# A change to a kernel

A Trainium2 kernel in raw Bass. Each change is traced through the code before it is run; then its result is given, and at the end why.

## The inputs

From the reference program:

~~~python
D_MODEL = 1024
BATCH = 1
SEQ = 256
DEPTH = 1
MEM_LEN = 256
MLA_NOPE = 128
MLA_ROPE = 64
MLA_V = 128
MLA_HEADS = D_MODEL // MLA_V
MLA_KV_RANK = 256
GLA_HEADS = 4
GLA_DK = D_MODEL // 2 // GLA_HEADS
GLA_DV = D_MODEL // GLA_HEADS
GLA_GATE_RANK = 16
GLA_GATE_NORMALIZER = 16.0
GLA_CHUNK = 64
MEM_HEADS = 4
MEM_DQK = 64
MEM_DV = D_MODEL // MEM_HEADS
N_BRANCHES = 3
D_FF = 4 * D_MODEL
ATTN_BLOCK = 128
ROPE_THETA = 10000.0
EPS = 1e-6
IN_SPLITS = (
    MLA_HEADS * (MLA_NOPE + MLA_ROPE),
    MLA_KV_RANK,
    MLA_ROPE,
    GLA_HEADS * GLA_DK,
    GLA_HEADS * GLA_DK,
    GLA_HEADS * GLA_DV,
    GLA_GATE_RANK,
    GLA_HEADS * GLA_DV,
    MEM_HEADS * MEM_DQK,
    N_BRANCHES * D_MODEL,
)
D_IN = sum(IN_SPLITS)
SSM_WIDTH = D_MODEL
SSM_GROUP = 16
SSM_GROUPS = SSM_WIDTH // SSM_GROUP
SSM_STATE = 64
SSM_CHUNK = 128
DT_MIN = 1e-3
DT_MAX = 1e-1
HEAD_DIM = 64
HEADS_PER_GROUP = D_MODEL // 128
DILATED_GROUPS = ((128, 1), (512, 4), (2048, 16))
def setup_inputs(seed=0):
    out = dict(first_inputs(seed))
    for name, value in second_inputs(seed + 1).items():
        if name != "x":
            out[name + "_2"] = value
    return out
def setup_inputs(seed=0):
    import zlib
    import numpy as np
    out = dict(_drawn_inputs(seed))
    spreads = {}
    factors = {'g_mix': 4.056,
     'b_gate': 8.0,
     'g_ckv': 8.0,
     'g_q_nope': 8.0,
     'g_k_nope': 8.0,
     'g_q_rope': 8.0,
     'g_k_rope': 8.0,
     'b_gla_gate': 8.0,
     'g_gla_out': 8.0,
     'g_mem': 8.0,
     'g_q_mem': 8.0,
     'g_k_mem': 8.0,
     'g_ffn': 3.342,
     'norm_w_2': 8.0,
     'lam_re_2': 64.0,
     'lam_im_2': 64.0,
     'log_dt_2': 64.0,
     'b_re_2': 64.0,
     'b_im_2': 64.0,
     'c_re_2': 64.0,
     'c_im_2': 64.0,
     'q_norm_w_2': 8.0,
     'k_norm_w_2': 8.0}
    for name, (base, spread) in spreads.items():
        noise = np.random.default_rng([zlib.crc32(name.encode()), seed]).standard_normal(out[name].shape)
        drawn = base * np.exp(spread * noise) if base else spread * noise
        out[name] = __import__('jax').numpy.asarray(drawn.astype(out[name].dtype))
    for name, factor in factors.items():
        out[name] = (out[name] * factor).astype(out[name].dtype)
    return out
~~~

## The kernel

This version passes the check below. Parts that the changes do not touch are left out, as marked.

~~~python
from contextlib import ExitStack
import concourse.bass as bass
from concourse import mybir
import numpy as np
F32 = mybir.dt.float32
I32 = mybir.dt.int32
ACT = mybir.ActivationFunctionType
ALU = mybir.AluOpType
AX = mybir.AxisListType
P = 128
SEQ = 256
TT = SEQ // P
DM = 1024
KD = DM // P
EPS = 1e-6
MH, NOPE, ROPE, DV = 8, 128, 64, 128
QW = NOPE + ROPE
# ... lines 18 to 30 left out
SG, SP_, SN = 64, 16, 64
ST = SG // 2
# ... lines 33 to 60 left out
T_LANE = 40
T_C = T_LANE + 6
# ... lines 63 to 65 left out
UP = 3
# ... lines 67 to 97 left out
JOBS = jobs_table()
# ... lines 99 to 122 left out
SEMAPHORES = {
# ... lines 124 to 136 left out
    "x_rows": "normalised tiles of x", "mem_rows": "normalised tiles of the memory", "ckv_rows": "tiles of the latent",
# ... lines 138 to 148 left out
    "y_rows": "a tile's half of the gated sum", "residual": "a tile's half of x with a branch's output added",
# ... lines 150 to 153 left out
    "ab_ready": "halves of the step times B", "mixer_out": "gated linear attention's output, normalised", "c_zero": "GpSimd: C zeroed",
    "c_ready": "quarters of C times f", "ca_ready": "halves of that times the step",
    "m0_ready": "TensorE: B times C, by group", "m0_taken": "that product out of PSUM",
# ... lines 157 to 165 left out
def taken(name):
    own = {"wo0": ("residual", 3), "wo1": ("residual", 4),
           "gate2": ("gate_in", 3), "gate3": ("gate_in", 4)}
    for i, g in enumerate(GROUPS):
        own[g + "a"], own[g + "b"] = ("first_out", i + 1), ("last_out", i + 1)
    if name in own:
        return own[name]
    by_dve = name in BY_DVE
    return ("taken_dve" if by_dve else "taken_act",
            sum(o not in own and (o in BY_DVE) == by_dve for o in OUTS[:OUTS.index(name) + 1]))
# ... lines 176 to 179 left out
def build(nc, d, out):
    with ExitStack() as ctx:
# ... lines 182 to 184 left out
        def sem(name):
            return sems[name]
# ... lines 187 to 192 left out
        hT = sb("hT", [P, KD, SEQ])
        xres = sb("xres", [P, TT, DM])
        st = sb("stats", [P, 400])
        gains = sb("gains", [P, sum(w for _, w in GAINS)])
        rope = sb("rope", [P, 2, TT, 40])
# ... lines 198 to 204 stand in the diff
            gain[name] = gains[:, at:at + w]
            at += w
        def col(name, i=0, n=1):
            a = COLS[name][0] + i
            return pcol[:, a:a + n]
        class Place:
            def __init__(self, at=0):
                self.at = at
            def __call__(self, n):
                a = self.at
                self.at += n
                assert self.at <= AR, self.at
# ... lines 217 to 220 left out
        q_tok = a1(3072)
        vg, mq_tok, mk_tok = q_tok[:, 0:2048], q_tok[:, 2048:2560], q_tok[:, 2560:3072]
# ... lines 223 to 227 left out
        knT = a1(2048); o_mem = knT
# ... lines 229 to 248 left out
        sum_rows = [knT, mem_tok, mem_tok]
        a2 = Place()
        cs = a2(ST * 2 * CH)
        hup = a2(8192)
        m0 = a2(256)
        lane = a2(12 * ST)
        cc = a2(4096)
        bt = a2(4096); c_turned = bt[:, 0:2048]
        work_at = a2.at
        xn2 = a2(2048)
        bexp = a2(4096)
        a2(2048)
        cnat, bnat, srow, tmp_c = arena[:, 4096:6144], arena[:, 13312:14336], arena[:, 6144:7680], arena[:, 2048:4096]
        up_t3, up_t2, up_rows = cs[:, 0:2048], cs[:, 2048:4096], cs[:, 4096:6144]
        up_q1, up_q5, up_z, up_v = (cs[:, 6144 + 512 * i:6656 + 512 * i] for i in range(4))
        mixed = Place(work_at)
        wmix = [[mixed(1024) for _ in range(3)] for _ in range(2)]
# ... lines 266 to 271 stand in the diff
        zs = a3(2048); xn3 = zs
        za = a3(1024)
        vd = a3(3072)
        assert a3.at <= ST * 2 * CH + 8192
# ... lines 276 to 278 left out
        hst = arena[:, work_at:work_at + 8 * 512]
# ... lines 280 to 287 left out
        assert a4.at <= ST * 2 * CH
# ... lines 289 to 292 left out
        lam = {}
        for i, name in enumerate(("cos", "sin", "mag", "fre", "fim", "ere", "eim", "sq", "sq2", "are", "aim", "mag2")):
            lam[name] = lane[:, 32 * i:32 * i + 32]
        pair = [ctx.enter_context(nc.psum_tensor(f"pair{i}", [P, 1024], F32)) for i in range(2)]
        bank = {k: [ctx.enter_context(nc.psum_tensor(f"{k}{i}", [P, 512], F32)) for i in range(2)]
                for k in ("turned", "score")}
        m0_bank = bank["score"][0]
        first, second = (pair[OUTS.index(f"g{UP + 3}{x}") % 2] for x in "ab")
        product = {1: bank["turned"][0][:, :], 2: first[:, 0:512], 3: first[:, 512:1024], 4: bank["score"][1][:, :], 5: second[:, 0:512],
                   6: second[:, 512:1024], 7: bank["score"][0][:, :]}
        def quarters(g):
            r = hup[:, 1024 * g:1024 * g + 1024].rearrange("p (k t) -> p k t", t=SEQ)
# ... lines 305 to 311 left out
        def group(i):
# ... lines 313 to 316 left out
            t2, t3 = (x.rearrange("p (k n) -> p k n", n=512) for x in ((sum_t2, sum_t3) if i < UP else (up_t2, up_t3)))
            rows = sum_rows[i] if i < UP else up_rows
            s1, s3, s2, s4 = (rows[:, 512 * n:512 * n + 512].rearrange("p (k t) -> p k t", t=P) for n in range(4))
            a11, a12, a21, a22 = (hT[:, k:k + 4, P * t:P * t + P] for t in range(2) for k in (0, 4))
            return h, (a11, a12, a21, a22), (b11, b12, b21, b22), (s1, s2, s3, s4), (t2, t3)
        def temporaries(i):
            return (copied_q1, copied_q5, sum_z, sum_v) if i < UP else (up_q1, up_q5, up_z, up_v)
        def quarter_of_hidden(i, n):
            t, g = n // 2, 2 * (i - UP) + n % 2
            return hup[:, 1024 * g:1024 * g + 1024].rearrange("p (k t) -> p k t", t=SEQ)[:, :, P * t:P * t + P]
        block = ctx.enter_context(nc.Block())
        @block.sync
        def _(sp):
# ... lines 330 to 333 left out
            sp.dma_start(xres[:, 0, :], d["x"][0, 0:P, :]).then_inc(sem("x_in0"), 16)
            sp.dma_start(xres[:, 1, :], d["x"][0, P:2 * P, :]).then_inc(sem("x_in1"), 16)
            rows_of(list(COLS)[4:])
            for n, j in enumerate(STREAMED):
                name, _, w, r0, rows, c0, cols = JOBS[j]
# ... lines 339 to 351 left out
            for t in range(TT):
                for i in range(2):
                    sp.wait_ge(sem("result"), 2 * t + i + 1)
                    sp.dma_start(out[0, P * t:P * t + P, 512 * i:512 * i + 512],
                                 xres[:, t, 512 * i:512 * i + 512]).then_inc(sem("stored"), 16)
            sp.wait_ge(sem("stored"), 64)
        @block.gpsimd
        def _(pool):
            count = [0]
            def link(ins):
                count[0] += 1
                ins.then_inc(sem("pool_step"), 1)
                pool.wait_ge(sem("pool_step"), count[0])
# ... lines 365 to 376 left out
            for n, i in enumerate(GATES):
                if n >= 2:
                    pool.wait_ge(sem("taken_dve"), taken(f"gate{GATES[n - 2]}")[1])
# ... lines 380 to 382 left out
            bx = bexp.rearrange("p (i j s c) -> p i j s c", i=2, j=ST, s=2)
# ... lines 384 to 390 left out
            pool.dma_start(srow[0:ST, 0:128], d["lam_re_2"][0].rearrange("(j a) n -> j (a n)", a=2)).then_inc(sem("ssm_in"), 16)
            pool.dma_start(srow[0:ST, 128:256], d["lam_im_2"][0].rearrange("(j a) n -> j (a n)", a=2)).then_inc(sem("ssm_in"), 16)
            pool.dma_start(srow[0:ST, 256:258], d["log_dt_2"][0:1, :].rearrange("o (j a) -> (o j) a", a=2)).then_inc(sem("ssm_in"), 16)
            pool.memset(cc, 0.0).then_inc(sem("c_zero"), 1)
# ... lines 395 to 403 left out
        def _(act):
            n_turn, count, squared = [0], [0], {}
            def link(ins):
                count[0] += 1
                ins.then_inc(sem("act_step"), 1)
                act.wait_ge(sem("act_step"), count[0])
# ... lines 410 to 412 left out
            def take(name, dst, func=ACT.Copy, scale=1.0, cols=512):
# ... lines 414 to 416 left out
                ins.then_inc(sem("taken_act"), 1)
            def turned(dst, n, scale=None, rows=P):
# ... lines 419 to 422 left out
                if scale is None:
                    act.activation(dst, src, ACT.Copy).then_inc(sem("turned_taken"), 1)
                else:
# ... lines 426 to 428 left out
                    ins.then_inc(sem("turned_taken"), 1)
# ... lines 430 to 433 left out
            def row_norm(t, src, lo, name, sink):
                act.activation(sink, src, ACT.Square, accum_out=st[:, 280 + lo // 2 + t:281 + lo // 2 + t]).then_inc(sem(name + "_ss"), 1)
                squared[name] = squared.get(name, 0) + 1
                act.wait_ge(sem(name + "_ss"), squared[name])
            def turned_rows(t, dst, gain_name=None):
                for g in range(2):
# ... lines 440 to 449 left out
                    ins.then_inc(sem("turned_taken"), 1)
# ... lines 451 to 456 left out
            def group_first(i, dst, scale=1.0):
# ... lines 458 to 461 left out
                act.activation(dst, src, ACT.Relu if i >= UP else ACT.Copy, scale=scale).then_inc(sem("group_act"), 1)
# ... lines 463 to 478 left out
            act.wait_ge(sem("turned_taken"), 1)
# ... lines 480 to 498 left out
            act.activation(aT[0:GR, :], p[0:GR, 0:SEQ], ACT.Copy).then_inc(sem("taken_act"), 1)
# ... lines 500 to 505 left out
            act.wait_ge(sem("taken_dve"), taken("gg")[1])
# ... lines 507 to 524 left out
            def exps(tag, n, parts):
                act.wait_ge(sem(tag + "_scores"), n + 1)
                for k, (a, w, t) in enumerate(parts):
# ... lines 528 to 535 left out
            for h in range(MH + 2):
# ... lines 537 to 543 left out
                if 1 <= h <= MH:
                    turned(softT[:, 512 * ((h - 1) % 2):512 * ((h - 1) % 2) + 384], 384)
                if h < MH:
# ... lines 547 to 555 left out
            def gate_sigmoid(n, half=None):
                g = gate_buf[:, 1024 * (n % 2):1024 * (n % 2) + 1024]
                if half is not None:
                    act.wait_ge(sem("gate_in"), 2 * half + n - 3)
                    g = g[:, 512 * half:512 * half + 512]
                else:
                    act.wait_ge(sem("taken_dve"), taken(f"gate{GATES[n]}")[1])
# ... lines 563 to 583 left out
            R = srow[0:ST, :].rearrange("p (k n) -> p k n", n=128)
            act.wait_ge(sem("ssm_in"), 16 * 9)
            act.activation(srow[0:ST, 258:260], srow[0:ST, 256:258], ACT.Exp).then_inc(sem("dt_ready"), 1)
            act.wait_ge(sem("theta"), 1)
            link(act.activation(R[:, 3, :], R[:, 3, :], ACT.Exp))
# ... lines 589 to 599 stand in the diff
            group_copy(UP, 1)
            for k in range(2, 4):
                turned(c_turned[:, 512 * k:512 * k + 512], 512)
            turned_rows(1, hT, "g_ffn")
            group_copy(UP, 5)
            square_first(UP)
            square_rest(UP)
            for i in range(UP + 1, UP + 4):
                group_copy(i, 1)
                group_copy(i, 5)
                if i == UP + 1:
# ... lines 611 to 614 left out
            for t in range(TT):
                act.wait_ge(sem("residual"), 2 * TT + 2 * t + 2)
                row_norm(t, xres[:, t, :], 0, "x", uT[:, 0:1024])
                turned_rows(t, hT, "norm_w_2")
            for i in range(2):
# ... lines 620 to 624 left out
                ins.then_inc(sem("taken_act"), 1)
# ... lines 626 to 628 left out
            for i in range(2):
# ... lines 630 to 636 left out
                ins.then_inc(sem("taken_act"), 1)
# ... lines 638 to 643 left out
            ins.then_inc(sem("taken_act"), 1)
            for n in range(6):
# ... lines 646 to 657 left out
                ins.then_inc(sem("taken_act"), 1)
# ... lines 659 to 680 left out
        def _(dve):
            count, n_score, own = [0], [0], {}
            def link(ins):
                count[0] += 1
                ins.then_inc(sem("dve_step"), 1)
                dve.wait_ge(sem("dve_step"), count[0])
            def step(ins):
                count[0] += 1
                ins.then_inc(sem("dve_step"), 1)
            def mark(ins, name):
                own[name] = own.get(name, 0) + 1
                ins.then_inc(sem(name), 1)
                dve.wait_ge(sem(name), own[name])
# ... lines 694 to 701 left out
            def tt(o, a, b, op):
                return dve.tensor_tensor(o, a, b, op)
            def bc(x, shape):
                return x.to_broadcast(shape)
# ... lines 706 to 714 left out
            def row_norm(t, src, dst, lo, name):
                own[name + "_s"] = own.get(name + "_s", 0) + 1
                dve.wait_ge(sem(name + "_ss"), own[name + "_s"])
                a = lo + 2 * t
                mean(st[:, a:a + 1], st[:, 280 + lo // 2 + t:281 + lo // 2 + t], DM)
                inverse_root(a, 1)
                mark(dve.tensor_scalar(dst, src, st[:, a + 1:a + 2], None, ALU.mult), name + "_rows")
# ... lines 722 to 755 left out
            def group_z(i):
                _, q5, z, _ = temporaries(i)
# ... lines 758 to 766 left out
            def group_middle(i, c12, c22):
                h = group(i)[0]
                q1, _, z, v = temporaries(i)
                dve.wait_ge(sem("group_product"), product_at(i, 6))
                dve.wait_ge(sem("group_act"), 3 * i + 3)
                link(tt(v, h[2], q1, ALU.subtract))
                mark(tt(c12, blocks(h[3], c12), blocks(v, c12), ALU.add), "first_out")
                mark(tt(c22, blocks(z, c22), blocks(v, c22), ALU.add), "second_out")
            def group_last(i, c21):
                dve.wait_ge(sem("group_product"), product_at(i, 4))
                mark(tt(c21, blocks(group(i)[0][4], c21), blocks(temporaries(i)[3], c21), ALU.subtract), "last_out")
            mark(dve.memset(st[:, 399:400], 1.0), "one_ready")
            for t in range(TT):
                row_norm(t, xres[:, t, :], xn1[:, DM * t:DM * t + DM], 0, "x")
            dve.wait_ge(sem("turned_taken"), 5)
            group_rows(0)
            group_t1(0)
            for t in range(TT):
                row_norm(t, mem_tok[:, DM * t:DM * t + DM], mem_tok[:, DM * t:DM * t + DM], 4, "mem")
# ... lines 786 to 795 left out
            dve.wait_ge(sem("turned_taken"), 9)
# ... lines 797 to 802 left out
            dve.wait_ge(sem("taken_act"), taken("ckv")[1])
            ck = ckv.rearrange("p (t c) -> p t c", c=RANK + ROPE)
            for t in range(TT):
                link(tt(qdec[:, 0:320], ck[:, t, :], ck[:, t, :], ALU.mult))
                link(dve.tensor_reduce(st[:, 284 + t:285 + t], qdec[:, 0:RANK], AX.X, ALU.add))
                link(dve.tensor_reduce(st[:, 286 + t:287 + t], qdec[:, RANK:RANK + ROPE], AX.X, ALU.add))
# ... lines 809 to 815 left out
            link(tt(kr, kr, bc(gain["g_k_rope"].unsqueeze(1), [P, TT, ROPE]), ALU.mult))
# ... lines 817 to 821 left out
            step(tt(tmp[0], x1, cos_a, ALU.mult))
            step(tt(tmp[1], x2, sin_a, ALU.mult))
            step(tt(tmp[2], x1, sin_a, ALU.mult))
            link(tt(tmp[3], x2, cos_a, ALU.mult))
            for i in range(2):
                link(tt(kp[:, :, 64 * i:64 * i + 32], tmp[0], tmp[1], ALU.subtract))
                mark(tt(kp[:, :, 64 * i + 32:64 * i + 64], tmp[2], tmp[3], ALU.add), "kpe_rows")
            qt3 = q_tok.rearrange("p (t c) -> p t c", c=MH * QW)
            group_t3(1)
            group_t2(1)
            group_z(1)
# ... lines 833 to 838 stand in the diff
                ins = tt(b4[:, 2 * i:2 * i + 2, :], p[:, 512 * i:512 * i + 512].rearrange("p (h s) -> p h s", s=SEQ),
                         bc(col("b_gla_gate", 2 * i, 2).unsqueeze(2), [P, 2, SEQ]), ALU.add)
            mark(ins, "taken_dve")
            dve.wait_ge(sem("gate_ln"), 1)
            link(dve.scalar_tensor_tensor(dec, bT, 0.0, dec, ALU.min, ALU.subtract))
# ... lines 844 to 856 stand in the diff
            q16 = q_tok.rearrange("p (g c) -> p g c", c=QW)
            mark(tt(q16[:, :, 0:NOPE], q16[:, :, 0:NOPE], bc(st[:, 48:64].unsqueeze(2), [P, 16, NOPE]), ALU.mult), "q_rows")
            link(tt(q16[:, :, NOPE:QW], q16[:, :, NOPE:QW], bc(st[:, 64:80].unsqueeze(2), [P, 16, ROPE]), ALU.mult))
            link(tt(q16[:, :, NOPE:QW], q16[:, :, NOPE:QW], bc(gain["g_q_rope"].unsqueeze(1), [P, 16, ROPE]), ALU.mult))
            q4 = q_tok.rearrange("p (t h c) -> p t h c", t=TT, c=QW)
            x1, x2 = q4[:, :, :, NOPE:NOPE + 32], q4[:, :, :, NOPE + 32:QW]
            cosb = bc(cos_a.unsqueeze(2), [P, TT, MH, 32])
            sinb = bc(sin_a.unsqueeze(2), [P, TT, MH, 32])
            tmp = [(qdec, kdec)[i // 2][:, 512 * (i % 2):512 * (i % 2) + 512].rearrange("p (t h c) -> p t h c", t=TT, c=32)
                   for i in range(4)]
            step(tt(tmp[0], x1, cosb, ALU.mult))
            step(tt(tmp[1], x2, sinb, ALU.mult))
            step(tt(tmp[2], x1, sinb, ALU.mult))
            link(tt(tmp[3], x2, cosb, ALU.mult))
            qp4 = qpe.rearrange("p (t h c) -> p t h c", t=TT, c=ROPE)
            link(tt(qp4[:, :, :, 0:32], tmp[0], tmp[1], ALU.subtract))
            mark(tt(qp4[:, :, :, 32:64], tmp[2], tmp[3], ALU.add), "qpe_rows")
            group_t1(2)
            dve.wait_ge(sem("taken_act"), taken("kv3")[1])
            k16 = kv_tok.rearrange("p (g c) -> p g c", c=NOPE + DV)
            kn = k16[:, :, 0:NOPE]
            link(tt(knT.rearrange("p (g c) -> p g c", c=NOPE), kn, kn, ALU.mult))
            link(dve.tensor_reduce(st[:, 80:96], knT.rearrange("p (g c) -> p g c", c=NOPE), AX.X, ALU.add))
            mean(st[:, 80:96], st[:, 80:96], NOPE)
            inverse_root(80, 16)
            mark(tt(kn, kn, bc(st[:, 96:112].unsqueeze(2), [P, 16, NOPE]), ALU.mult), "k_rows")
# ... lines 883 to 912 left out
            for h in range(MH + 2):
                if h < MH:
# ... lines 915 to 922 left out
            dve.wait_ge(sem("taken_act"), taken("mk")[1])
# ... lines 924 to 973 left out
            for i in range(9):
# ... lines 975 to 1007 left out
                    dve.wait_ge(sem("dve_step"), count[0])
                    if i + 1 < 8:
                        level_diff(i + 1)
                if i == 7:
                    for k in range(4):
                        q = slice(32 * k, 32 * k + 32)
# ... lines 1014 to 1023 left out
            for t in range(TT):
                link(tt(junk, og3[:, t, :], og3[:, t, :], ALU.mult))
                link(dve.tensor_reduce(st[:, 176 + 4 * t:180 + 4 * t], junk.rearrange("p (h c) -> p h c", c=GV), AX.X, ALU.add))
# ... lines 1027 to 1029 left out
            link(tt(o8, o8, bc(st[:, 184:192].unsqueeze(2), [P, 8, GV]), ALU.mult))
# ... lines 1031 to 1045 left out
            def residual(name, i, t):
                p = arrived(name, t)
                x = xres[:, t, 512 * i:512 * i + 512]
                return tt(x, p[:, 512 * t:512 * t + 512], x, ALU.add)
            R = srow[0:ST, :].rearrange("p (k n) -> p k n", n=128)
# ... lines 1051 to 1053 left out
            dtb = bc(srow[0:ST, 258:260].unsqueeze(2), [ST, 2, SN])
# ... lines 1055 to 1057 left out
            mark(reduce_angle(sinr, cosr, ST), "theta")
# ... lines 1059 to 1062 left out
            mark(residual("wo0", 0, 0), "residual")
# ... lines 1064 to 1069 left out
            link(tt(fre, fre, kk, ALU.add))
            link(tt(fre, fre, den, ALU.mult))
            link(tt(fim, t2, lr, ALU.mult))
            link(tt(kk, t1, li, ALU.mult))
# ... lines 1074 to 1080 stand in the diff
            link(tt(lam["mag2"], lam["mag"], lam["mag"], ALU.mult))
            dve.wait_ge(sem("bexp_ready"), 4)
            bx = bexp.rearrange("p (i j s c) -> p i j s c", i=2, j=ST, s=2)
            ta, tb = (tmp_c[:, 1024 * i:1024 * i + 1024].rearrange("p (j c) -> p j c", c=32) for i in range(2))
            ar, ai = (bc(lam[k].unsqueeze(2), [P, ST, 32]) for k in ("are", "aim"))
            def step_times_b(i):
                step(tt(ta, bx[:, 0, :, 1, :], (ar, ai)[i], ALU.mult))
# ... lines 1088 to 1116 stand in the diff
                    step(tt(ta, cv[:, 1, 0], (ar, ai)[i], ALU.mult))
                    link(tt(tb, cv[:, 1, 1], (ai, ar)[i], ALU.mult))
                    mark(tt(cv[:, 0, i], (ta, tb)[i], (tb, ta)[i], (ALU.add, ALU.subtract)[i]), "ca_ready")
            def hidden(i):
                return (quarter_of_hidden(i, 1), quarter_of_hidden(i, 3))
            dve.wait_ge(sem("turned_taken"), T_X)
            _, (a11, a12, a21, a22), _, (s1, s2, s3, s4), _ = group(UP)
            mark(tt(s1, a21, a22, ALU.subtract), "group_rows")
            mark(tt(s3, a11, a21, ALU.subtract), "group_rows")
            group_t3(UP)
            link(tt(s2, s3, a22, ALU.add))
            mark(tt(s4, a12, s2, ALU.subtract), "group_rows")
            def mix(g):
                (a11, a12, a21, a22), (b11, b12, b21, b22), (s1, s2, s3, s4), (t2, t3, t4) = quarters(g)
                dve.wait_ge(sem("ff_ready"), squared_blocks(g))
                if g >= 2:
                    dve.wait_ge(sem("half_done"), done(f"down{g - 2}", 1))
                step(tt(s3, a21, a11, ALU.subtract))
                link(tt(s1, a21, a22, ALU.subtract))
                link(tt(s2, a11, s1, ALU.subtract))
                mark(tt(s4, a12, s2, ALU.subtract), "rows_mixed")
                n = STREAMED.index(JOB[f"down{g}"])
                dve.wait_ge(sem(f"weights{n % RING}"), 16 * (n // RING + 1))
                link(tt(t3, b12, b22, ALU.add))
# ... lines 1141 to 1152 stand in the diff
                    dve.wait_ge(sem("m0_ready"), 1)
                    mark(dve.tensor_copy(m0, m0_bank[:, 0:256]), "m0_taken")
                if i == UP + 3:
                    dve.wait_ge(sem("turned_taken"), T_B)
                    mix(0)
                group_z(i)
                group_t4(i)
                group_middle(i, *hidden(i))
# ... lines 1161 to 1217 stand in the diff
            link(dve.tensor_copy(q1, product[1]))
            step(tt(x[0][0], x[0][0], q1, ALU.add))
            dve.wait_ge(sem("product"), 2)
            link(tt(v, product[6], q1, ALU.subtract))
            step(tt(x[1][0], x[1][0], v, ALU.subtract))
            dve.wait_ge(sem("product"), 3)
            link(tt(w5, product[5], v, ALU.add))
            step(tt(x[0][1], x[0][1], w5, ALU.add))
            link(tt(x[1][1], x[1][1], w5, ALU.add))
            dve.wait_ge(sem("product"), 4)
            mark(tt(x[0][1], product[3], x[0][1], ALU.add), "residual")
            dve.wait_ge(sem("product"), 5)
            mark(tt(x[0][0], product[2], x[0][0], ALU.add), "residual")
            row_norm(0, xres[:, 0, :], xn3[:, 0:DM], 0, "x")
            dve.wait_ge(sem("product"), 6)
            mark(tt(x[1][1], product[7], x[1][1], ALU.add), "residual")
            link(tt(x[1][0], x[1][0], product[7], ALU.subtract))
# ... lines 1235 to 1240 stand in the diff
                mark(tt(x, x, raw, ALU.mult), "z_silu")
            def dqk(n):
                g = n % 3
                name, gn = (f"dq{g}", "q_norm_w_2") if n < 3 else (f"dk{g}", "k_norm_w_2")
                dve.wait_ge(sem("taken_act"), taken(name)[1])
                r16 = raw.rearrange("p (g c) -> p g c", c=DD)
                link(dve.tensor_reduce(st[:, 192:208], raw2.rearrange("p (g c) -> p g c", c=DD), AX.X, ALU.add))
                mean(st[:, 192:208], st[:, 192:208], DD)
                inverse_root(192, 16)
                link(tt(r16, r16, bc(st[:, 208:224].unsqueeze(2), [P, 16, DD]), ALU.mult))
                link(tt(r16, r16, bc(gain[gn][:, DD * g:DD * g + DD].unsqueeze(1), [P, 16, DD]), ALU.mult))
                r4 = raw.rearrange("p (t h c) -> p t h c", t=TT, c=DD)
                y1, y2 = r4[:, :, :, 0:8], r4[:, :, :, 8:16]
                cb, sb_ = (bc(rope[:, k, :, 32:40].unsqueeze(2), [P, TT, DH, 8]) for k in range(2))
                tm = [raw2[:, 128 * i:128 * i + 128].rearrange("p (t h c) -> p t h c", t=TT, c=8) for i in range(4)]
                step(tt(tm[0], y1, cb, ALU.mult))
                step(tt(tm[1], y2, sb_, ALU.mult))
                step(tt(tm[2], y2, cb, ALU.mult))
                link(tt(tm[3], y1, sb_, ALU.mult))
                link(tt(y1, tm[0], tm[1], ALU.subtract))
# ... lines 1261 to 1263 left out
            for i in range(2):
                dve.wait_ge(sem("taken_act"), taken(f"us{i}")[1])
                for h in range(2):
                    for jj in range(2):
                        for s in range(2):
                            q, r = 64 * h + 32 * jj, 64 * jj + 32 * s
                            ins = dve.tensor_copy(v4[r:r + 32, 4 * i:4 * i + 4, h, :], u4[q:q + 32, 4 * i:4 * i + 4, :, s])
                            step(ins) if (h, jj, s) != (1, 1, 1) else mark(ins, "u2_ready")
# ... lines 1272 to 1277 left out
            for m in range(8):
                for b in range(2):
# ... lines 1280 to 1282 left out
                    cos_, sin_ = (bc(c4[:, j:j + 3:2, k:k + 1, :], [P, 2, 2, CH]) for k in range(2))
                    step(tt(m1, w4, cos_, ALU.mult))
                    taken_score(tt(m2, w4, sin_, ALU.mult))
                    dve.wait_ge(sem("dve_step"), count[0])
                    step(tt(m1[:, :, 0, :], m1[:, :, 0, :], m2[:, :, 1, :], ALU.add))
                    link(tt(m1[:, :, 1, :], m1[:, :, 1, :], m2[:, :, 0, :], ALU.subtract))
                    for h in range(2):
                        mg = bc(lam["mag2"][:, j + 2 * h:j + 2 * h + 1], [P, CH])
                        for i in range(2):
                            ins = dve.tensor_tensor_scan(m2[:, h, i, :], mg, m1[:, h, i, :], 0.0, ALU.mult, ALU.add)
                            step(ins) if (h, i) != (1, 1) else link(ins)
# ... lines 1294 to 1296 left out
                    hs = hst[:, 512 * (n % 8):512 * (n % 8) + 512].rearrange("p (h i c) -> p h i c", h=2, i=2)
                    step(tt(m1, m2, cos_, ALU.mult))
                    link(tt(m2, m2, sin_, ALU.mult))
                    mark(tt(hs[:, :, 0, :], m1[:, :, 0, :], m2[:, :, 1, :], ALU.subtract), "h_ready")
# ... lines 1301 to 1346 left out
            dve.wait_ge(sem("taken_act"), taken("glu0")[1])
            mark(tt(yssT[:, 0:1024], sig_glu[:, 0:1024], gz[:, 0:1024], ALU.mult), "yss")
            dve.wait_ge(sem("taken_act"), taken("glu1")[1])
# ... lines 1350 to 1352 left out
            s3 = asig.rearrange("p (t c) -> p t c", c=DM)
# ... lines 1354 to 1372 left out
        def _(pe):
# ... lines 1374 to 1390 left out
            def is_turned(name):
                pe.wait_ge(sem("turned_taken"), turned_at[name])
            def matmuls(name, half):
                j = JOB[name]
                _, o, w, r0, rows, c0, cols = JOBS[j]
# ... lines 1396 to 1424 left out
            def half_job(name, half, sub=0, of=1):
                j = JOB[name]
                o = JOBS[j][1]
                if half == 0 and sub == 0:
                    if JOBS[j][2]:
                        n = STREAMED.index(j)
                        pe.wait_ge(sem(f"weights{n % RING}"), 16 * (n // RING + 1))
                    i = OUTS.index(o)
                    if i >= 2 and FIRST_JOB[o] == name:
                        by, v = taken(OUTS[i - 2])
                        pe.wait_ge(sem(by), v)
                mm = matmuls(name, half)
                n = len(mm)
                lo, hi = n * sub // of, n * (sub + 1) // of
                for o_, s, m, a, b in mm[lo:hi]:
                    ins = pe.matmul(o_, s, m, start=a, stop=b)
                if sub == of - 1:
                    assert HALVES[finished[0]] == (name, half), (HALVES[finished[0]], name, half)
                    finished[0] += 1
                    ins.then_inc(sem("half_done"), 1)
# ... lines 1445 to 1459 left out
            def group_multiply(i, q, channels=False):
# ... lines 1461 to 1467 left out
                def rows_summed(n):
                    pe.wait_ge(sem("group_rows"), (0, 3, 6)[(i > 0) + (i >= UP)] + n)
# ... lines 1470 to 1515 left out
            pe.wait_ge(sem("x_rows"), 1)
            turn_rows("x first", xn1, 0)
            pe.wait_ge(sem("x_rows"), 2)
# ... lines 1519 to 1542 left out
            pe.wait_ge(sem("taken_act"), taken("ga")[1])
# ... lines 1544 to 1605 left out
            for i in range(9):
                fill(["mv1", "gate0", "gate1", "gate4", "gate5"], i + 1, 2)
                if i < EH:
                    b = unit("score")
                    r = slice(64 * (i % 2), 64 * (i % 2) + 64)
# ... lines 1611 to 1618 left out
                if 2 <= i < EH + 2:
                    h = i - 2
                    is_turned(f"mem{h}")
                    pe.wait_ge(sem("taken_act"), taken("mv1")[1])
# ... lines 1623 to 1655 left out
            half_job("gate2", 0)
            half_job("gate3", 0)
            half_job("gate2", 1)
            half_job("gate3", 1, 0, 2)
            pe.wait_ge(sem("y_rows"), 2)
            turn_rows("y", o_mla, 0)
            half_job("gate3", 1, 1, 2)
            is_turned("y")
            half_job("wo0", 0)
            half_job("wo1", 0, 0, 2)
            pe.wait_ge(sem("y_rows"), 4)
# ... lines 1667 to 1673 stand in the diff
            assert n_unit["turned"] == T_LANE, n_unit
            def turn_c(m):
# ... lines 1676 to 1681 stand in the diff
            half_job("wo1", 1, 1, 2)
            is_turned("x")
            group_multiply(UP, 1, True)
            for m in range(2, 4):
                turn_c(m)
            assert n_unit["turned"] == T_C, n_unit
            pe.wait_ge(sem("x_rows"), 4)
            turn_rows("x", xn2, 1)
            assert n_unit["turned"] == T_X, n_unit
            group_multiply(UP, 2, True)
            group_multiply(UP, 5, True)
            for q in (7, 3, 6, 4):
                group_multiply(UP, q, True)
            group_multiply(UP + 1, 1, True)
            group_multiply(UP + 1, 5, True)
            pe.wait_ge(sem("ab_ready"), 2)
            pe.wait_ge(sem("c_ready"), 4)
            for k in range(8):
                turn("b", [bexp[:, 512 * k + P * m:512 * k + P * m + P] for m in range(4)])
# ... lines 1701 to 1717 stand in the diff
                (a11, a12, _, a22), (b11, b12, b21, b22), (s1, s2, s3, s4), (t2, t3, t4) = quarters(g)
                rows, weights = {1: (a11, b11), 2: (a12, b21), 3: (s4, b22), 4: (a22, t4), 5: (s1, b12), 6: (s2, t2), 7: (s3, t3)}[q]
                for k in range(2):
                    ins = pe.matmul(product[q], rows[:, k, :], weights[:, k, :], start=g == 0 and k == 0,
# ... lines 1722 to 1727 left out
            pe.wait_ge(sem("turned_taken"), n_unit["turned"])
            pe.wait_ge(sem("m0_taken"), 1)
            for g in range(6):
# ... lines 1731 to 1734 left out
                if g == 0:
                    by, v = taken(f"g{UP + 3}a")
# ... lines 1737 to 1744 left out
                if g == 0:
                    by, v = taken(f"g{UP + 3}b")
# ... lines 1747 to 1769 left out
            pe.wait_ge(sem("x_rows"), 5)
# ... lines 1771 to 1773 left out
            half_job("us0", 0)
            pe.wait_ge(sem("x_rows"), 6)
            turn_rows("x", xn3, 1)
            half_job("us1", 0)
# ... lines 1778 to 1812 left out
            pe.wait_ge(sem("turned_taken"), n_unit["turned"])
# ... lines 1814 to 1947 left out
~~~

## The check

Each version is built for the chip and then run in the instruction-level simulator with its race detector on. The run must end, and the outputs must be finite and agree with the reference within bounds. A version can fail by a data race, a semaphore race, a deadlock, NaN or inf, wrong values, a read of memory that it has not written, or a refusal by the build. The simulator fills memory that was never written with NaN and refuses most reads of bytes that still belong to an earlier tile. The race detector takes semaphore waits and drains, with what follows from them, as order. Queue order serves between TensorE's matmuls and transposes, except in the row-tile case below; on another engine it does not order a compute instruction's write after an earlier compute instruction's read, whatever the distance. It also counts as data races, when nothing orders them, two engines on one PSUM bank and 32-partition quadrant, reads included; two matmuls from different row tiles of one tiling mode into one bank and quadrant; and two Pool instructions in which different Q7 cores both read or both write the same 16 partitions, the cores being counted from each operand's start partition. A wait on an engine's compute instruction covers its earlier compute instructions. Most reads of SBUF or PSUM bytes last written under another tensor's name are refused, padding included.

## Change 1, to the kernel above

~~~diff
--- before.py
+++ after.py
@@ -198,7 +198,7 @@
         posi = sb("posi", [P, 2 * TT], I32)
         posf = sb("posf", [P, 2 * TT])
         carry = sb("carry", [P, 4])
-        AR = 33700
+        AR = 33860
         arena = sb("arena", [P, AR])
         gain, at = {}, 0
         for name, w in GAINS:
@@ -266,6 +266,7 @@
         rmix = [[mixed(256) for _ in range(4)] for _ in range(2)]
         assert mixed.at <= a2.at
         mixed_rows = arena[:, mixed.at - 2048:mixed.at]
+        powers = [[a2(ST) for _ in range(2)] for _ in range(7)]
         tmp_cs = hT[:, :, :].rearrange("p k n -> p (k n)")
         a3 = Place(ST * 2 * CH)
         uT = a3(2048)
@@ -589,11 +590,11 @@
             link(act.activation(R[:, 5, :], R[:, 5, :], ACT.Sin))
             act.activation(R[:, 4, :], R[:, 4, :], ACT.Sin).then_inc(sem("trig"), 1)
             turned_rows(1, hT)
-            act.wait_ge(sem("residual"), 2)
-            row_norm(0, xres[:, 0, :], 0, "x", hup[:, 0:1024])
             turned(lane[:, 0:160], 160)
             for k in range(2):
                 turned(c_turned[:, 512 * k:512 * k + 512], 512)
+            act.wait_ge(sem("residual"), 2)
+            row_norm(0, xres[:, 0, :], 0, "x", hup[:, 0:1024])
             turned_rows(0, hT, "g_ffn")
             act.wait_ge(sem("residual"), 4)
             row_norm(1, xres[:, 1, :], 0, "x", hup[:, 0:1024])
@@ -833,6 +834,17 @@
             group_t4(1)
             group_middle(1, qt3[:, 0, 512:1024], qt3[:, 1, 512:1024])
             group_last(1, qt3[:, 1, 0:512])
+            def q_squares(h0, h1):
+                for t in range(TT):
+                    qt = q_tok[:, MH * QW * t + QW * h0:MH * QW * t + QW * h1]
+                    sq = knT[:, 0:QW * (h1 - h0)]
+                    if h1 == MH:
+                        dve.wait_ge(sem("taken_act"), taken("q2")[1])
+                    link(tt(sq, qt, qt, ALU.mult))
+                    s3 = sq.rearrange("p (h c) -> p h c", c=QW)
+                    link(dve.tensor_reduce(st[:, 16 + 8 * t + h0:16 + 8 * t + h1], s3[:, :, 0:NOPE], AX.X, ALU.add))
+                    link(dve.tensor_reduce(st[:, 32 + 8 * t + h0:32 + 8 * t + h1], s3[:, :, NOPE:QW], AX.X, ALU.add))
+            q_squares(0, 5)
             p = arrived("gg")
             b4 = bT.rearrange("p (h s) -> p h s", s=SEQ)
             for i in range(2):
@@ -844,13 +856,7 @@
             for i in range(2 * GH):
                 link(dve.tensor_tensor_scan(bT[:, P * i:P * i + P], bc(st[:, 399:400], [P, P]), dec[:, P * i:P * i + P],
                                             0.0, ALU.mult, ALU.add))
-            dve.wait_ge(sem("taken_act"), taken("q2")[1])
-            for t in range(TT):
-                qt = q_tok[:, MH * QW * t:MH * QW * (t + 1)]
-                link(tt(knT[:, 0:1536], qt, qt, ALU.mult))
-                s3 = knT[:, 0:1536].rearrange("p (h c) -> p h c", c=QW)
-                link(dve.tensor_reduce(st[:, 16 + 8 * t:24 + 8 * t], s3[:, :, 0:NOPE], AX.X, ALU.add))
-                link(dve.tensor_reduce(st[:, 32 + 8 * t:40 + 8 * t], s3[:, :, NOPE:QW], AX.X, ALU.add))
+            q_squares(5, 8)
             mean(st[:, 16:32], st[:, 16:32], NOPE)
             mean(st[:, 32:48], st[:, 32:48], ROPE)
             inverse_root(16, 32)
@@ -1074,7 +1080,6 @@
             link(tt(fim, fim, kk, ALU.subtract))
             mark(tt(fim, fim, den, ALU.mult), "lane_rows")
             mark(residual("wo1", 1, 0), "residual")
-            row_norm(0, xres[:, 0, :], xn2[:, 0:DM], 0, "x")
             dve.wait_ge(sem("turned_taken"), T_LANE)
             link(tt(lam["are"], lam["mag"], lam["cos"], ALU.mult))
             link(tt(lam["aim"], lam["mag"], lam["sin"], ALU.mult))
@@ -1088,29 +1093,30 @@
                 link(tt(tb, bx[:, 1, :, 1, :], (ai, ar)[i], ALU.mult))
                 mark(tt(bx[:, i, :, 0, :], ta, tb, (ALU.subtract, ALU.add)[i]), "ab_ready")
             step_times_b(0)
+            row_norm(0, xres[:, 0, :], xn2[:, 0:DM], 0, "x")
             step_times_b(1)
             mark(residual("wo0", 0, 1), "residual")
             group_t1(UP)
             mark(residual("wo1", 1, 1), "residual")
             row_norm(1, xres[:, 1, :], xn2[:, DM:2 * DM], 0, "x")
             cv = cc.rearrange("p (e i j c) -> p e i j c", e=2, i=2, c=32)
-            def c_times_f():
-                dve.wait_ge(sem("turned_taken"), T_C)
-                dve.wait_ge(sem("c_zero"), 1)
+            def c_times_f(i):
+                if i == 0:
+                    dve.wait_ge(sem("turned_taken"), T_C)
+                    dve.wait_ge(sem("c_zero"), 1)
                 cr, ci = (c_turned[:, 1024 * i:1024 * i + 1024].rearrange("p (j c) -> p j c", c=32) for i in range(2))
                 fr, fi = (bc(lam[k].unsqueeze(2), [P, ST, 32]) for k in ("fre", "fim"))
                 ta, tb = (mixed_rows[:, 1024 * i:1024 * i + 1024].rearrange("p (j c) -> p j c", c=32) for i in range(2))
-                for i in range(2):
-                    step(tt(ta, cr, (fr, fi)[i], ALU.mult))
-                    link(tt(tb, ci, (fi, fr)[i], ALU.mult))
-                    for a in range(2):
-                        q = slice(64 * a, 64 * a + 64)
-                        w = slice(16 * a, 16 * a + 16)
-                        if i == 0:
-                            ins = tt(cv[q, 1, i, :, w], ta[q, :, w], tb[q, :, w], ALU.subtract)
-                        else:
-                            ins = dve.scalar_tensor_tensor(cv[q, 1, i, :, w], ta[q, :, w], -1.0, tb[q, :, w], ALU.mult, ALU.subtract)
-                        mark(ins, "c_ready")
+                step(tt(ta, cr, (fr, fi)[i], ALU.mult))
+                link(tt(tb, ci, (fi, fr)[i], ALU.mult))
+                for a in range(2):
+                    q = slice(64 * a, 64 * a + 64)
+                    w = slice(16 * a, 16 * a + 16)
+                    if i == 0:
+                        ins = tt(cv[q, 1, i, :, w], ta[q, :, w], tb[q, :, w], ALU.subtract)
+                    else:
+                        ins = dve.scalar_tensor_tensor(cv[q, 1, i, :, w], ta[q, :, w], -1.0, tb[q, :, w], ALU.mult, ALU.subtract)
+                    mark(ins, "c_ready")
             def c_times_step():
                 ta, tb = (mixed_rows[:, 1024 * i:1024 * i + 1024].rearrange("p (j c) -> p j c", c=32) for i in range(2))
                 for i in range(2):
@@ -1141,12 +1147,19 @@
                 mark(tt(b12, b11, b12, ALU.add), "weights_mixed")
                 link(tt(t2, b12, b22, ALU.add))
                 mark(tt(t4, t2, b21, ALU.add), "weights_mixed")
+            def squared_turn(k):
+                re, im = (lam["cos"], lam["sin"]) if k == 0 else powers[k - 1]
+                link(tt(lam["sq"], re, re, ALU.mult))
+                link(tt(lam["sq2"], im, im, ALU.mult))
+                link(tt(powers[k][1], re, im, ALU.mult))
+                link(dve.tensor_scalar(powers[k][1], powers[k][1], 2.0, None, ALU.mult))
+                link(tt(powers[k][0], lam["sq"], lam["sq2"], ALU.subtract))
             for i in range(UP, UP + 4):
                 if i > UP:
                     group_t3(i)
                 group_t2(i)
                 if i == UP:
-                    c_times_f()
+                    c_times_f(0)
                 if i == UP + 1:
                     c_times_step()
                 if i == UP + 2:
@@ -1161,57 +1174,49 @@
                 if i < UP + 3:
                     group_t1(i + 1)
                 group_last(i, quarter_of_hidden(i, 2))
-            def square():
-                link(tt(lam["sq"], lam["ere"], lam["ere"], ALU.mult))
-                link(tt(lam["sq2"], lam["eim"], lam["eim"], ALU.mult))
-                link(tt(lam["eim"], lam["ere"], lam["eim"], ALU.mult))
-                link(dve.tensor_scalar(lam["eim"], lam["eim"], 2.0, None, ALU.mult))
-                link(tt(lam["ere"], lam["sq"], lam["sq2"], ALU.subtract))
+                if i == UP:
+                    c_times_f(1)
+                if UP < i < UP + 3:
+                    for k in range(3 * (i - UP - 1), 3 * (i - UP)):
+                        squared_turn(k)
             c4 = cs.rearrange("p (j r t) -> p j r t", r=2, t=CH)
             def turns_begin():
                 link(dve.memset(c4[:, :, 0, 0:1], 1.0))
                 link(dve.memset(c4[:, :, 1, 0:1], 0.0))
-                link(dve.tensor_copy(lam["ere"], lam["cos"]))
-                link(dve.tensor_copy(lam["eim"], lam["sin"]))
-                square()
             def turns_real(n, js):
                 w = js.stop - js.start
                 a, b = (tmp_cs[:, 1024 * i:1024 * i + w * n].rearrange("p (j t) -> p j t", t=n) for i in range(2))
-                er, ei = (bc(lam[k][:, js].unsqueeze(2), [P, w, n]) for k in ("ere", "eim"))
+                er, ei = (bc(x[:, js].unsqueeze(2), [P, w, n]) for x in powers[n.bit_length() - 1])
                 step(tt(a, c4[:, js, 0, 0:n], er, ALU.mult))
                 link(tt(b, c4[:, js, 1, 0:n], ei, ALU.mult))
                 link(tt(c4[:, js, 0, n:2 * n], a, b, ALU.subtract))
             def turns_imag(n, js):
                 w = js.stop - js.start
                 a, b = (tmp_cs[:, 1024 * i:1024 * i + w * n].rearrange("p (j t) -> p j t", t=n) for i in range(2))
-                er, ei = (bc(lam[k][:, js].unsqueeze(2), [P, w, n]) for k in ("ere", "eim"))
+                er, ei = (bc(x[:, js].unsqueeze(2), [P, w, n]) for x in powers[n.bit_length() - 1])
                 step(tt(a, c4[:, js, 0, 0:n], ei, ALU.mult))
                 link(tt(b, c4[:, js, 1, 0:n], er, ALU.mult))
                 link(tt(c4[:, js, 1, n:2 * n], a, b, ALU.add))
             every, low, high = slice(0, ST), slice(0, ST // 2), slice(ST // 2, ST)
             mix(1)
+            squared_turn(6)
             turns_begin()
             for n in (1, 2, 4):
                 turns_real(n, every)
                 turns_imag(n, every)
-                square()
             mix(2)
             for n in (8, 16):
                 turns_real(n, every)
                 turns_imag(n, every)
-                square()
             mix(3)
             turns_real(32, every)
+            mix(4)
             turns_imag(32, every)
-            square()
-            mix(4)
+            mix(5)
             turns_real(64, low)
-            mix(5)
+            mix(6)
             turns_imag(64, low)
-            mix(6)
-            turns_real(64, high)
             mix(7)
-            turns_imag(64, high)
             x = [[xres[:, t, 512 * i:512 * i + 512] for i in range(2)] for t in range(TT)]
             q1, v, w5 = (hT[:, 2 * i:2 * i + 2, :].rearrange("p k n -> p (k n)") for i in range(3))
             dve.wait_ge(sem("product"), 1)
@@ -1235,6 +1240,8 @@
             dve.wait_ge(sem("half_done"), done("down7", 1))
             mark(tt(x[1][0], product[4], x[1][0], ALU.add), "residual")
             row_norm(1, xres[:, 1, :], xn3[:, DM:2 * DM], 0, "x")
+            turns_real(64, high)
+            turns_imag(64, high)
             def z_silu(z):
                 dve.wait_ge(sem("taken_act"), taken(z)[1])
                 x = za if z == "za" else zs[:, 1024 * int(z[2]):1024 * int(z[2]) + 1024]
@@ -1667,7 +1674,6 @@
             turn_rows("y", o_mla, 1)
             half_job("wo1", 0, 1, 2)
             is_turned("y")
-            half_job("wo0", 1)
             R = srow[0:ST, :].rearrange("p (k n) -> p k n", n=128)
             pe.wait_ge(sem("lane_rows"), 1)
             turn("lane", [R[:, k, :] for k in (4, 5, 3, 7, 8)])
@@ -1676,6 +1682,7 @@
                 turn("c", [cnat[:, 512 * m + P * a:512 * m + P * a + P] for a in range(4)])
             for m in range(2):
                 turn_c(m)
+            half_job("wo0", 1)
             half_job("wo1", 1, 0, 2)
             pe.wait_ge(sem("x_rows"), 3)
             turn_rows("x", xn2, 0)
@@ -1701,17 +1708,18 @@
             assert n_unit["turned"] == T_B, n_unit
             for q in (2, 7, 3, 6, 4):
                 group_multiply(UP + 1, q, True)
-            group_multiply(UP + 2, 1, True)
             bx = bexp.rearrange("p (i j s c) -> p i j s c", i=2, j=ST, s=2)
-            for j in range(ST):
-                q = slice(32 * (j % 4), 32 * (j % 4) + 32)
-                for k in range(2):
-                    a = 2048 + 1024 * k + 32 * j
-                    ins = pe.matmul(m0_bank[q, 32 * (j // 4):32 * (j // 4) + 32], bx[:, k, j, 1, :], cc[:, a:a + 32],
-                                    start=k == 0, stop=k == 1)
-            ins.then_inc(sem("m0_ready"), 1)
-            for q in (5, 2, 7, 3, 6, 4):
-                group_multiply(UP + 2, q, True)
+            for n, q_ in enumerate((1, 5, 2, 7, 3, 6, 4)):
+                group_multiply(UP + 2, q_, True)
+                if n < 4:
+                    for j in range(8 * n, 8 * n + 8):
+                        q = slice(32 * (j % 4), 32 * (j % 4) + 32)
+                        for k in range(2):
+                            a = 2048 + 1024 * k + 32 * j
+                            ins = pe.matmul(m0_bank[q, 32 * (j // 4):32 * (j // 4) + 32], bx[:, k, j, 1, :], cc[:, a:a + 32],
+                                            start=k == 0, stop=k == 1)
+                    if n == 3:
+                        ins.then_inc(sem("m0_ready"), 1)
             for q in (1, 5, 2, 7, 3, 6, 4):
                 group_multiply(UP + 3, q, True)
             def multiply(q, g):
~~~

### Trace

1. The hunks, in order.
 - AR goes from 33700 to 33860.
 - `powers`, 14 slices of 32 columns, is taken from `a2`.
 - ACT: the tile-0 residual wait and `row_norm` move behind the lane turn and two C turns.
 - DVE: the squares of q are split into `q_squares(0, 5)`, before `arrived("gg")`, and `q_squares(5, 8)`; they touch `knT`, `q_tok` and `st[16:48]`.
 - DVE: `row_norm(0)` into `xn2` moves between the two `step_times_b` calls.
 - DVE: `c_times_f` is split in two; `squared_turn` fills `powers` inside the group loop.
 - DVE: `square()` is gone, `turns_*` read `powers`, and the schedule among the `mix` calls changes.
 - DVE: `turns_real(64, high)` and `turns_imag(64, high)` move behind the last `row_norm(1)`.
 - PE: `half_job("wo0", 1)` moves behind the turns of C; the m0 matmuls are interleaved with group UP+2.

2. Arena. With CH = 128 (from SSM_CHUNK), `cs` takes 8192 columns, `hup` ends at 16384, `m0` 16640, `lane` 17024, `cc` 21120, `bt` 25216, `xn2` 27264, `bexp` 31360, the spare block 33408. `powers` is 7·2·32 = 448, ending at 33856 ≤ 33860. `mixed` ends at 25216 + 6144 + 2048 = 33408, so `mixed_rows` is 31360..33408 and does not meet `powers`. The total SBUF sum cannot be formed from the printed lines; growth is 640 bytes a partition. An older tenant of 33408..33700 belongs to the first phase; DVE writes `powers` only after waiting on products and copies of group UP, which PE and ACT issue after that phase.

3. The reordered turns. PE issues y, lane, c0, c1, x tile 0, c2, c3, x tile 1. ACT takes the y rows, lane, c0, c1, `turned_rows(0, hT, "g_ffn")`, c2, c3, `turned_rows(1, ...)`. The order matches, and T_C = T_LANE + 6 counts 2 + 2 + 2. Can a cycle form? PE's lane turn waits for `lane_rows`. DVE reaches that mark using `residual("wo0", 0, 0)`, which reads half 0 of wo0, issued earlier. DVE's moved `row_norm(0)` waits for ACT's `x_ss`, which waits for residual 2 and the turns of c0 and c1; the first follows from `residual("wo1", 1, 0)`, ahead of DVE's wait for T_LANE. Half jobs keep their relative order wo1/0, wo0/1, wo1/1, so the HALVES assertion holds. No cycle.

4. `q_squares(0, 5)` reads columns 0..960 of each 1536-wide tile. Who wrote those? `group_middle(1, ...)` and `group_last(1, ...)` write three 512-wide blocks on DVE, each under `mark`, which waits. The fourth, tile 0 columns 0..512, is ACT's through `group_first`; `group_middle` waits for `group_act` at 3·1+3 = 6, the third increment of group 1. Heads 5..8 cover 960..1536, and `h1 == MH` brings the q2 wait. Slices 16+8t+h0 to 16+8t+h1 join up to 8 per tile. `knT` served as `sum_rows[0]`; PE's group-0 reads precede the group-1 products already awaited. This closes.

5. The split of `c_times_f`. The comprehension variable `i` has its own scope, so the parameter survives. PE waits for `c_ready` 4 after `group_multiply(UP + 1, 5)`. DVE gives the last two after `group_last(UP)`, which needs only group UP's products, all issued earlier on PE. `c_times_step` follows at UP+1. ACT's overwrite of `bt` comes after that PE wait. It closes.

6. m0. At n = 3 the last matmul, j = 31, k = 1, carries `m0_ready`. Before it PE must finish q 1, 5, 2, 7 of group UP+2. DVE waits for `m0_ready` after `group_t3` and `group_t2` of that group, with `group_t1` done an iteration before; `group_t4` comes later, but q 4 is last on PE. By the pairing in `multiply`, 7 uses t3 and 4 uses t4. The printed lines show no cycle; the waits inside `group_multiply` are left out. Each j has its start and its add back to back in one quadrant. The Trainium skill's PSUM page says `first_mm` clears one bank in the written quadrants, so another bank's products between them do no harm.

7. Powers. The old code squared once before n = 1, then after each n: n = 1 used the first square, n = 64 the seventh. Now `n.bit_length() - 1` gives 0 for 1, 3 for 8, 6 for 64. k = 0..2 are made at UP+1, 3..5 at UP+2, 6 after `mix(1)`; each instruction is linked. Values agree.

8. The moved tail. The temporaries are `tmp_cs = hT[:, :, :].rearrange("p k n -> p (k n)")`, all 2048 columns of hT. For `high`, w = 16 and n = 64, so w·n = 1024: `a` is columns 0..1024 and `b` 1024..2048, and each call writes the whole of hT. What lives in hT there? Formerly these calls ran before the final sums, with q1, v and w5 placed in hT afterwards. Now they come after `row_norm(0, ..., xn3[:, 0:DM], ...)`, whose mark makes `x_rows` 5, and after `row_norm(1, ...)`, which makes it 6.

9. What does `x_rows` 5 release? PE has `pe.wait_ge(sem("x_rows"), 5)`, then left-out lines, then `half_job("us0", 0)`, then a wait for 6 and `turn_rows("x", xn3, 1)`. ACT runs `turned_rows(t, hT, "norm_w_2")` for t = 0, 1, writing normalised tiles of x into hT for the next projections. Does anything hold DVE back until these are consumed? Between `row_norm(1)` and `turns_real(64, high)` stands no wait; inside them are only `link` waits on DVE's own `dve_step`. DVE's last ACT-side wait is `x_ss` for tile 1, which comes after tile 0's turned rows in ACT's queue, so at best tile 0's writes are ordered before; tile 1's are not. Nor are PE's reads of hT for us0 ordered against DVE's overwrite. In the other direction, ACT's tile-1 write waits for `x_rows` 6, which DVE marks before these turns, so nothing makes ACT wait for DVE's reads of `a` and `b`. The accesses overlap in the same columns on all partitions.

10. The overwrite also destroys the tile-0 columns of hT, and may lose those of tile 1, so values would be wrong too; but the unordered accesses by DVE, ACT and PE on hT are present on every schedule, and the detector meets them when they occur. The earlier hunks close on the printed lines. The forecast is a data race on hT, from the turns for n = 64, high half.

Verdict before the run: it fails with a data race (chance of passing: 4 in 100).

### Result

The version failed with a data race.

~~~text
RaceCondition: Single-core race (core 0)
WRITE(hT) without proper synchronization with prior op READ(hT) which is PE instruction #1633, but this WRITE is only synchronized with PE instructions through #1608.
Prior Instruction I-5287 :  PE Matmult out=[dt.float32@pair0_set+768:[[1024, 128], [1, 128]]] in=[dt.float32@hT_set:[[2048, 128], [1, 128]], dt.float32@ring_set+4480:[[12288, 128], [1, 128]]] start_tensor_calc=True stop_tensor_calc=False tile_size=(128, 128) tile_position=(0, 0) 
Current Instruction I-2457 : DVE TensorTensor wait:S[x_rows]>=6 out=[dt.float32@hT_set:[[2048, 128], [1, 1024]]] in=[dt.float32@arena_set+4096:[[33860, 128], [256, 16], [1, 64]], dt.float32@arena_set+33808:[[33860, 128], [1, 16], [0, 64]]] op=AluOpType.mult  update:S[dve_step]++1
~~~

## Trying a fix

Steps 8 and 9 found it: DVE I-2457 is the first product of `turns_real(64, high)`, with `powers[6][0]` at 33792 + 16 = 33808. It overwrites hT while PE #1633 is ordered only through #1608. The turns must precede `x_rows` 5, yet follow the last use of `w5`.

~~~diff
--- before.py
+++ after.py
@@ -1230,4 +1230,6 @@
             step(tt(x[0][1], x[0][1], w5, ALU.add))
             link(tt(x[1][1], x[1][1], w5, ALU.add))
+            turns_real(64, high)
+            turns_imag(64, high)
             dve.wait_ge(sem("product"), 4)
             mark(tt(x[0][1], product[3], x[0][1], ALU.add), "residual")
@@ -1241,6 +1243,4 @@
             mark(tt(x[1][0], product[4], x[1][0], ALU.add), "residual")
             row_norm(1, xres[:, 1, :], xn3[:, DM:2 * DM], 0, "x")
-            turns_real(64, high)
-            turns_imag(64, high)
             def z_silu(z):
                 dve.wait_ge(sem("taken_act"), taken(z)[1])
~~~

The `link` on `x[1][1]` covers every read of `q1`, `v` and `w5`, so hT is dead there, and the turns finish before DVE raises `x_rows` to 5, which PE awaits before turning new rows. No semaphore count or column total changes. PE's earlier hT reads precede products already awaited. The remaining risk is a second fault behind this one, in left-out lines or in the values, since the first run stopped here. Chance of passing: 88 in 100.

The patched version passed the check.

The run confirms that the message's race is gone and no other appeared; the patched version was not run on a chip. The patch cures the fault. It gives up the place behind the last `row_norm(1, ...)`: the turns now stand ahead of the mark of `x_rows` 5. The try's "must precede `x_rows` 5" holds only while the scratch is hT and no wait gives hT back to DVE and holds later writers off; other, free scratch would also do. Its "yet follow the last use of `w5`" is too strict: straight behind `mix(7)`, before `q1` is written into hT, is another place, where the passing kernel had the last of these calls. No run tested the other hunks singly.

## Why change 1 failed

A buffer may serve as scratch only until the mark that lets other engines use it again, unless waits order the scratch accesses against those engines' accesses. Here `x_rows` 5 and 6 release hT to the next phase, and DVE waiting for its own mark orders no access of another engine that the mark released. Before the change these turns ran ahead of both marks, which protected them. The rule comes from the message and the check. The Trainium skill's overview calls unsynchronised access a real hazard, so a chip would likely be harmed: hT holds live normalised rows (not run).

The trace in hindsight. Steps 8 and 9 decided it, and they hold. Step 2's older tenant, step 4's `group_first` and step 6's `group_multiply` waits rest on left-out lines; the passing run of the patched version leaves those hunks unchanged and reports nothing against them. Step 9's ACT overlap and step 10's wrong values were not reported, since the run stopped at the first race; the patched version has neither, as its turns are finished with hT before `x_rows` 5.

To carry over. When work is moved later in one engine's stream, check where its scratch lives and whether a semaphore marked before the new position has already let other engines write or read that buffer.
